# A change to a kernel

A Trainium2 kernel in raw Bass. Each change is traced through the code before it is run; then its result is given, and at the end why.

## The inputs

From the reference program:

~~~python
D_MODEL = 1024
BATCH = 1
SEQ = 256
DEPTH = 2
HEAD_DIM = 64
GROUP_HEADS = 4
GROUP_WIDTH = GROUP_HEADS * HEAD_DIM
N_GROUPS = 4
MIX_WIDTH = N_GROUPS * GROUP_WIDTH
ROPE_THETA = 10000.0
EPS = 1e-6
Q_BLOCK = 128
NEG = -1e30
MLA_Q_RANK = 192
MLA_KV_RANK = 128
MLA_NOPE = 64
MLA_ROPE = 32
MLA_V = 64
MLA_QK = MLA_NOPE + MLA_ROPE
SWA_KV_HEADS = 2
WINDOW = 128
MOBA_BLOCK = 256
MOBA_TOPK = 3
D_FF = 2816
CONV_WIDTH = 3
PLE_DIM = 256
SB_COLS = 3 * GROUP_WIDTH
MLA_COLS = MLA_Q_RANK + MLA_KV_RANK + MLA_ROPE
SWA_COLS = GROUP_WIDTH + 2 * SWA_KV_HEADS * HEAD_DIM
MOBA_COLS = 3 * GROUP_WIDTH
OFF_SB = 0
OFF_MLA = OFF_SB + SB_COLS
OFF_SWA = OFF_MLA + MLA_COLS
OFF_MOBA = OFF_SWA + SWA_COLS
N_IN = OFF_MOBA + MOBA_COLS
kernel_name = 'hybrid_parallel_head_groups_block'
_drawn_inputs = setup_inputs
def setup_inputs(seed: int = 0) -> dict:
    key = jax.random.key(seed)
    ks = jax.random.split(key, 32)
    f32 = jnp.float32
    def nrm(k, shape, fan_in):
        return jax.random.normal(k, shape, f32) * (fan_in ** -0.5)
    def gain(k, shape):
        return 1.0 + 0.05 * jax.random.normal(k, shape, f32)
    L = DEPTH
    return {
        'x': jax.random.normal(ks[0], (BATCH, SEQ, D_MODEL), f32),
        'p': jax.random.normal(ks[1], (DEPTH, BATCH, SEQ, PLE_DIM), f32),
        'positions': jnp.tile(jnp.arange(SEQ, dtype=jnp.int32)[None, :], (BATCH, 1)),
        'attn_norm': gain(ks[2], (L, D_MODEL)),
        'w_in': nrm(ks[3], (L, D_MODEL, N_IN), D_MODEL),
        'mla_q_norm': gain(ks[4], (L, MLA_Q_RANK)),
        'mla_w_uq': nrm(ks[5], (L, MLA_Q_RANK, GROUP_HEADS * MLA_QK), MLA_Q_RANK),
        'mla_kv_norm': gain(ks[6], (L, MLA_KV_RANK)),
        'mla_w_ukv': nrm(ks[7], (L, MLA_KV_RANK, GROUP_HEADS * (MLA_NOPE + MLA_V)), MLA_KV_RANK),
        'mla_q_gain': gain(ks[8], (L, MLA_QK)),
        'mla_k_gain': gain(ks[9], (L, MLA_QK)),
        'swa_q_gain': gain(ks[10], (L, HEAD_DIM)),
        'swa_k_gain': gain(ks[11], (L, HEAD_DIM)),
        'swa_sinks': 0.5 * jax.random.normal(ks[12], (L, GROUP_HEADS), f32),
        'moba_q_gain': gain(ks[13], (L, HEAD_DIM)),
        'moba_k_gain': gain(ks[14], (L, HEAD_DIM)),
        'group_norm': gain(ks[15], (L, MIX_WIDTH)),
        'w_o': nrm(ks[16], (L, MIX_WIDTH, D_MODEL), MIX_WIDTH * 2 * DEPTH),
        'ffn_norm': gain(ks[17], (L, D_MODEL)),
        'w_up': nrm(ks[18], (L, D_MODEL, 2 * D_FF), D_MODEL),
        'conv_w': nrm(ks[19], (L, CONV_WIDTH, 2 * D_FF), CONV_WIDTH),
        'conv_b': 0.01 * jax.random.normal(ks[20], (L, 2 * D_FF), f32),
        'w_down': nrm(ks[21], (L, D_FF, D_MODEL), D_FF * 2 * DEPTH),
        'ple_proj': nrm(ks[22], (L, PLE_DIM, D_MODEL), PLE_DIM * 2 * DEPTH),
        'ple_gate': nrm(ks[23], (L, D_MODEL, D_MODEL), D_MODEL),
    }
def setup_inputs(seed=0):
    import zlib
    import numpy as np
    out = dict(_drawn_inputs(seed))
    spreads = {}
    factors = {'mla_q_norm': 4.667,
     'mla_q_gain': 4.278,
     'mla_k_gain': 4.526,
     'swa_q_gain': 4.066,
     'swa_k_gain': 4.485,
     'swa_sinks': 64.0,
     'moba_q_gain': 4.8,
     'moba_k_gain': 4.567,
     'conv_b': 8.0}
    for name, (base, spread) in spreads.items():
        noise = np.random.default_rng([zlib.crc32(name.encode()), seed]).standard_normal(out[name].shape)
        drawn = base * np.exp(spread * noise) if base else spread * noise
        out[name] = __import__('jax').numpy.asarray(drawn.astype(out[name].dtype))
    for name, factor in factors.items():
        out[name] = (out[name] * factor).astype(out[name].dtype)
    return out
~~~

## The kernel

This version passes the check below. Parts that the changes do not touch are left out, as marked.

~~~python
from contextlib import ExitStack
import numpy as np
import concourse.bass as bass
from concourse import mybir
F32 = mybir.dt.float32
F32R = mybir.dt.float32r
BF16 = mybir.dt.bfloat16
I32 = mybir.dt.int32
ALU = mybir.AluOpType
ACT = mybir.ActivationFunctionType
AX = mybir.AxisListType
P = 128
D = 1024
SEQ = 256
DEPTH = 2
TT = SEQ // P
KT = D // P
H = 4
HD = 64
GW = H * HD
# ... lines 21 to 23 left out
QR, KVR = 192, 128
# ... lines 25 to 27 left out
FT = DFF // P
# ... lines 29 to 41 left out
RING = 3
DEEP = 6
# ... lines 44 to 49 left out
WO_ROWS = [(0, 2), (2, 2), (6, 1), (7, 1), (4, 2)]
GATE_ROWS = [(0, 2), (2, 2), (4, 2), (6, 1), (7, 1)]
U_WO = len(WIN_PARTS)
U_PROJ = U_WO + len(WO_ROWS)
U_FFN = U_PROJ + 1
STEPS = FT // 2
LOOP_FROM = 3
# ... lines 57 to 63 stand in the diff
U_LOOP = unit_gate(LOOP_FROM)
U_AFTER = U_LOOP + 6 * LOOPS
U_GATE = U_AFTER + 2
UNITS = U_GATE + len(GATE_ROWS)
assert UNITS % DEEP == 0 and LOOPS * 2 + LOOP_FROM == STEPS
MAGIC = 1.5 * 2.0 ** 23
TWO_PI = [6.28125, 0.0019353071693331003, 1.0253691153482577e-11]
SLOT = 2048
COLS = ([n * w for _, w, _, n in WIN_PARTS] + [n * D for _, n in WO_ROWS]
# ... lines 73 to 79 left out
ST_L = _cols(8)
# ... lines 81 to 91 left out
ST_ALL = _at[0]
GROUP_ORDER = [SB, MLA, MOBA, SWA]
PER_LAYER = {
    "x_squared": 8, "roots": 12, "hn_ready": 8, "xT_ready": 12, "hT_act": 2, "hT_dve": 2,
    "xT_high": 12, "xT_low": 12, "pr_ready": 6, "squared": 7, "sums_ready": 4, "ssk_ready": 1,
    "lat_done": 2, "lat_T": 2, "cT_ready": 2, "mla_up": 2, "mla_up_ready": 4, "v_ready": 6,
    "mla_qk": 2, "mla_T": 2, "mT_ready": 4, "conv_T": 1, "conv_ready": 1, "moba_qk": 1,
    "moba_T": 2, "mobaT_ready": 2, "swa_qk": 1, "swa_T": 2, "swaT_ready": 2, "sbT_ready": 2,
# ... lines 100 to 106 stand in the diff
    "x_done": 4, "tables": 1, "sg_landed": 16, "uq_landed": 16, "uq2_landed": 16,
    "ukv_landed": 16, "conv_landed": 16, "p_landed": 16, "ng_landed": 16, "gain_landed": 16,
}
PAIRED = (0, 2, 1, 3)
GROUPED = (0, 1, 2, 3)
PART_BANKS = (5, 4, 6)
PART_COLS = (slice(512, 1024), slice(0, 512), slice(1024, 1536))
PARTS = 3
AT_START, AT_MIDDLE, AT_GATE = (4, 5, 6, 7), (5, 6, 4, 7), (0, 1, 2, 3)
PROJ_BANKS = (5, 6, 7, 4)
# ... lines 117 to 121 left out
def build(nc, x_in, p_in, positions, w_in, w_uq, w_ukv, norm_gains, small_gains, w_o, w_up,
          conv_rows, w_down, ple_proj, ple_gate, out):
    with ExitStack() as ctx:
        def sb(name, shape, dt=F32):
            return ctx.enter_context(nc.sbuf_tensor(name, shape, dt))
        def sem(name):
            return ctx.enter_context(nc.semaphore(name))
        with nc.sbuf_tensor("raw", [P, DEEP, SLOT], F32) as raw:
            pass
        wl = sb("wl", [P, DEEP, SLOT], F32R)
        wh = sb("wh", [P, RING, SLOT], F32R)
        x = sb("x", [P, TT, D])
        hn = sb("hn", [P, TT, D])
        hT = sb("hT", [P, KT, SEQ])
        hT_h = sb("hT_h", [P, KT, SEQ], F32R)
        hT_l = sb("hT_l", [P, KT, SEQ], F32R)
        gT_h = sb("gT_h", [P, 2, 2, SEQ], F32R)
        gT_l = sb("gT_l", [P, 2, 2, SEQ], F32R)
        pT = sb("pT", [P, 2, SEQ])
        ng = sb("ng", [P, 3 * D])
        sg = sb("sg", [P, S_ALL])
        uq = sb("uq", [P, 2, H * QK])
        ukv = sb("ukv", [P, H * 2 * HD])
        p_sb = sb("p_sb", [P, TT, PLE])
# ... lines 146 to 178 left out
        ps = ctx.enter_context(nc.psum_tensor("ps", [P, 8, 512], F32))
# ... lines 180 to 193 left out
        w_used = sem("w_used")
# ... lines 195 to 201 left out
        F = {name: sem(name) for name in PER_LAYER}
# ... lines 203 to 212 left out
        def unit_done(eng, layer, u, turn=0):
            eng.wait_ge(w_used, turn * 6 + (layer * UNITS + u + 1 + RING))
# ... lines 215 to 222 left out
        def _(sp):
            for t in range(TT):
                sp.dma_start(x[:, t, :], x_in[0, t * P:(t + 1) * P, :]).then_inc(x_landed[t], 16)
            for layer in range(DEPTH):
                base = before(layer)
                def load(src, u, turn=0):
                    slot, k = u % DEEP, src.shape[1]
                    if layer or u >= DEEP:
                        sp.wait_ge(w_used, turn * 6 + (layer * UNITS + u - DEEP + 1 + RING))
# ... lines 232 to 267 left out
        def _(pool):
# ... lines 269 to 271 left out
            for j in range(HD // 2):
                freq = float(np.float32(ROPE_THETA ** (-2.0 * j / HD)))
                last = pool.memset(inv_freq[:, j:j + 1], freq)
            last.then_inc(consts_made, 1)
# ... lines 276 to 284 left out
            def chained(ins):
                steps[0] += 1
                ins.then_inc(pool_step, 1)
                pool.wait_ge(pool_step, steps[0])
            def mean(a, n, width):
                return pool.tensor_scalar(stat(a, n), stat(a, n), 1.0 / width, EPS, ALU.mult,
                                          ALU.add)
            def inverse_root(a, n):
                return pool.tensor_tensor(stat(a + n, n), stat(a, n), neg_half[:, 0:n], ALU.pow)
            for layer in range(DEPTH):
                base = before(layer)
                def low(u, turn=0):
                    slot, n = u % DEEP, COLS[u]
                    pool.wait_ge(h_made, turn * 6 + highs(layer, u))
                    pool.tensor_tensor(wl[:, slot, 0:n], raw[:, slot, 0:n],
                                       wh[:, u % RING, 0:n].bitcast(F32), ALU.subtract
                                       ).then_inc(ffn_l_made, 1)
                def x_root(n, t):
# ... lines 303 to 306 left out
                    pool.tensor_tensor(stat(ST_X + 6 + t), stat(ST_X + 4 + t), neg_half[:, 0:1],
                                       ALU.pow).then_inc(F["roots"], 1)
                def group_root(n):
                    pool.wait_ge(F["group_sq"], base["group_sq"] + TT * (n + 1))
                    chained(mean(ST_G + 4 * n, TT, GW))
                    inverse_root(ST_G + 4 * n, TT).then_inc(F["roots"], 1)
                def query_scale(rs, r, width):
                    pool.tensor_scalar(stat(rs, 8).rearrange("p (t h) -> p t h", t=TT), r,
                                       width ** -0.5, 0.0, ALU.mult, ALU.add
                                       ).then_inc(F["roots"], 1)
                def heads_root(a, kh, rs, n):
                    m = TT * (H + kh)
                    pool.wait_ge(F["sums_ready"], base["sums_ready"] + n)
# ... lines 320 to 325 left out
                def make_tables():
                    for i, c in enumerate((S_SWAQ, S_SWAK, S_MOBAQ, S_MOBAK)):
                        def gain(a, n):
                            return sg[:, a:a + n].unsqueeze(1).broadcast_to([P, TT, n])
                        for o, table, g in (
                                (gc[:, i], rope_c[:], gain(c, HD)),
                                (gs[:, i, :, 0:32], rope_s[:, :, 0:32], gain(c + 32, 32)),
# ... lines 333 to 346 stand in the diff
                                           .broadcast_to([P, TT, H]), ALU.add))
                chained(mean(ST_M, 16, QK))
                chained(inverse_root(ST_M, 16))
# ... lines 350 to 357 left out
                pool.wait_ge(F["hn_ready"], base["hn_ready"] + 8)
# ... lines 359 to 369 left out
        def _(act):
# ... lines 371 to 390 left out
            for layer in range(DEPTH):
                base = before(layer)
                def high(u, turn=0):
                    slot, n = u % DEEP, COLS[u]
                    act.wait_ge(raw_landed[slot],
                                (turn * (6 // DEEP) + (layer * (UNITS // DEEP) + u // DEEP + 1)) * 16)
                    last = u - RING
                    while last in WHOLE:
                        last -= RING
                    act.wait_ge(w_used, turn * 6 + (layer * UNITS + last + 1 + RING))
                    act.activation(wh[:, u % RING, 0:n], raw[:, slot, 0:n], ACT.Copy
                                   ).then_inc(h_made, 1)
                def x_high(n, banks):
                    for k in range(4):
                        t, half = divmod(k, 2)
                        act.wait_ge(F["xT_ready"], base["xT_ready"] + n + k + 1)
                        if n == 0 and t == 1:
                            act.wait_ge(F["hT_dve"], base["hT_dve"] + half + 1)
# ... lines 409 to 411 left out
                def copied(dst, src, ready, n, done, **kw):
                    if ready == "unit":
                        unit_done(act, layer, n)
                    else:
                        act.wait_ge(F[ready], base[ready] + n)
                    act.activation(dst, src, ACT.Copy, **kw).then_inc(F[done], 1)
                def exps(g, rs, den, order=PAIRED):
# ... lines 419 to 422 left out
                    for part in range(PARTS):
                        act.wait_ge(F["softmax_bias"], base["softmax_bias"] + PARTS * g + part + 1)
                        cols = range(ST_ALL)[part_heads(order, part)]
# ... lines 426 to 434 left out
                def group_squares(n):
                    c = GROUP_ORDER[n] * GW
                    act.wait_ge(F["group_out"], base["group_out"] + n + 1)
                    for t in range(TT):
                        act.activation(junk(t), hn[:, t, c:c + GW], ACT.Square,
                                       accum_out=stat(ST_G + 4 * n + t)
                                       ).then_inc(F["group_sq"], 1)
                def junk(t):
# ... lines 443 to 449 stand in the diff
                    act.wait_ge(F["xT_ready"], base["xT_ready"] + half + 1)
                    act.activation(hT[:, 4 * half:4 * half + 4, 0:P],
                                   ps[:, AT_START[half], :].rearrange("p (k n) -> p k n", k=4),
                                   ACT.Copy).then_inc(F["hT_act"], 1)
                x_high(0, AT_START)
# ... lines 455 to 467 left out
                    act.activation(rot[:, t, 0:MLA_COLS], pr[:, 0, t, 0:MLA_COLS], ACT.Square
                                   ).then_inc(F["squared"], 1)
                high(3)
                copied(qkT_sb[:, 0:2, :], ps[:, 2, :].rearrange("p (k n) -> p k n", k=2),
                       "unit", M_SB_Q, "sbT_ready", scale=HD ** -0.5)
                copied(pT[:], ps[:, 6, :].rearrange("p (k n) -> p k n", k=2), "p_T", 1, "pT_ready")
                high(4)
                for t in range(TT):
                    copied(cT[:, :, t * P:(t + 1) * P],
                           ps[:, 4 + t, 0:384].rearrange("p (k n) -> p k n", k=3),
                           "lat_T", 1 + t, "cT_ready")
                copied(qkT_sb[:, 2:4, :], ps[:, 3, :].rearrange("p (k n) -> p k n", k=2),
                       "unit", M_SB_K, "sbT_ready")
                high(5)
                act.dma_start(ng[:, D:3 * D], norm_gains[layer, D:3 * D].partition_broadcast(P)
                              ).then_inc(F["ng_landed"], 16)
                if layer + 1 < DEPTH:
                    act.wait_ge(F["hn_ready"], base["hn_ready"] + 4)
# ... lines 486 to 492 left out
                act.wait_ge(F["sums_ready"], base["sums_ready"] + 1)
# ... lines 494 to 513 left out
                for b in range(3):
                    c = slice(b * 512, (b + 1) * 512)
# ... lines 516 to 527 stand in the diff
                        copied(mT[0:QK, a, :, t * P:(t + 1) * P],
                               ps[0:QK, a, :].rearrange("p (k n) -> p k n", k=H),
                               "mla_T", 1 + t, "mT_ready")
                high(10)
                for b in range(3):
                    c = slice(b * 512, (b + 1) * 512)
                    act.wait_ge(F["sb_minus"], base["sb_minus"] + b + 1)
                    act.activation(sb_e[:, c], ps[:, 4 + b, :], ACT.Exp
                                   ).then_inc(F["sb_probs"], 1)
# ... lines 537 to 558 left out
                for t in range(TT):
                    copied(qkT_swa[:, :, t * P:(t + 1) * P],
                           ps[:, 2 + t, 0:384].rearrange("p (k n) -> p k n", k=3),
                           "swa_T", 1 + t, "swaT_ready")
                exps(1, RS_MOBA, DENS[1])
                group_mix(1)
                high(13)
                group_squares(2)
# ... lines 567 to 572 stand in the diff
                high(U_FFN)
                def pp_out(n):
                    copied(pp[n], ps[:, PROJ_BANKS[n], :], *(
                        ("proj_done", n + 1) if n < 3 else ("unit", U_PROJ)), "pp_ready")
# ... lines 577 to 590 left out
                def mlp(s, par, this, u, turn=0):
# ... lines 592 to 594 left out
                    if not (isinstance(s, int) and s < 2):
                        act.wait_ge(F["g_low"], base["g_low"] + s - 1)
# ... lines 597 to 605 left out
                    act.activation(cv[par][:, 0:2, :], cv[par][:, 0:2, :], ACT.Silu
                                   ).then_inc(F["silu"], 1)
                    act.wait_ge(F["prod"], base["prod"] + s + 1)
                    if not (isinstance(s, int) and s < 2):
                        unit_done(act, layer, this + 2, turn)
                    act.activation(gT_h[:, par], cv[par][:, 0:2, :], ACT.Copy
                                   ).then_inc(F["g_high"], 1)
# ... lines 613 to 625 left out
                for b in range(4):
                    t, c = quarter(b)
                    if b < 3:
                        act.wait_ge(F["gate_ready"], base["gate_ready"] + b + 1)
# ... lines 630 to 638 left out
        def _(pe):
            pe.sem_inc(w_used, RING)
            pe.wait_ge(consts_made, 12)
            for layer in range(DEPTH):
                base = before(layer)
                def unit(u, turn=0):
                    if u in WHOLE:
                        pe.wait_ge(raw_landed[u % DEEP],
                                   (layer * (UNITS // DEEP) + u // DEEP + 1) * 16)
                    elif u < U_FFN:
                        pe.wait_ge(l_made, lows(layer, u))
                    else:
                        pe.wait_ge(ffn_l_made, turn * 6 + ffn_lows(layer, u))
                    return u % DEEP, u % RING
                def split_product(dst, a_h, a_l, b_h, b_l, start, stop):
                    pe.matmul(dst, a_h, b_h, start=start, stop=False, skip_group_check=True)
# ... lines 655 to 676 stand in the diff
                        for k in range(KT):
                            c = slice(k * 256 + j * P, k * 256 + (j + 1) * P)
                            mm = split_product(ps[:, bank, j * 256:(j + 1) * 256],
# ... lines 680 to 687 stand in the diff
                        pe.wait_ge(F[ready[0]], base[ready[0]] + ready[1] + k + 1)
                        for j in range(4):
                            c = (4 * half + j) * P
                            mm = pe.transpose(ps[:, banks[k], j * P:(j + 1) * P],
                                              src[:, t, c:c + P], ident[:])
                        mm.then_inc(F["xT_ready"], 1)
                def wide(u, n, k0, act_h, act_l, first, last, name=None, turn=0, split=None):
                    slot, high = unit(u, turn)
                    for b in range(4):
                        t, half = divmod(b, 2)
                        tok = slice(t * P, (t + 1) * P)
                        if split is not None and half == 0:
                            pe.wait_ge(F["xT_low"], base["xT_low"] + split + 2 * t + 2)
                        for k in range(n):
                            c = slice(k * D + half * 512, k * D + half * 512 + 512)
                            mm = split_product(ps[:, b, :],
                                               act_h[:, k0 + k, tok], act_l[:, k0 + k, tok],
                                               wh[:, high, c], wl[:, slot, c],
                                               first and k == 0, last and k == n - 1)
                        if b < 3 and name:
                            mm.then_inc(F[name], 1)
                    mm.then_inc(w_used, 1)
                def scores(g, q, k, prev_mask, order=PAIRED):
                    def tile_0(heads):
                        for h in heads:
                            o = ps[:, 4, h * P:(h + 1) * P]
                            pe.matmul(o, q(h)[:, 0:P], k(h)[:, 0:P], start=(h == 0), stop=False,
                                      skip_group_check=True)
                            mm = pe.matmul(o, ident_b[:], causal[:], start=False, stop=True,
                                           skip_group_check=True)
# ... lines 718 to 742 left out
                def pv(g, v, bank, order=PAIRED):
                    for part in range(PARTS):
# ... lines 745 to 751 left out
                        for i, h in enumerate(order[part:part + 2]):
                            for k in range(TT):
                                c = PART_COLS[part].start + i * 256 + k * P
                                mm = pe.matmul(ps[:, bank, 256 + h * HD:256 + (h + 1) * HD],
                                               pt[:, c:c + P], v(h, k), start=(k == 0),
                                               stop=(k == TT - 1), skip_group_check=True)
# ... lines 758 to 766 stand in the diff
                for a in range(4):
                    mm = pe.transpose(ps[:, 7, a * 44:a * 44 + 44], conv_raw[:, a, :],
# ... lines 769 to 775 left out
                mm.then_inc(F["p_T"], 1)
# ... lines 777 to 783 left out
                pe.wait_ge(F["uq_landed"], base["uq_landed"] + 16)
                pe.wait_ge(F["uq2_landed"], base["uq2_landed"] + 16)
                pe.wait_ge(F["ukv_landed"], base["ukv_landed"] + 16)
                pe.wait_ge(F["cT_ready"], base["cT_ready"] + 2)
                pe.wait_ge(F["conv_ready"], base["conv_ready"] + 1)
                pe.wait_ge(F["pT_ready"], base["pT_ready"] + 1)
                for t in range(TT):
                    tok = slice(t * P, (t + 1) * P)
                    o = ps[:, 4 + 2 * t, 0:H * QK]
                    pe.matmul(o, cT[:, 0, tok], uq[:, 0, :], start=True, stop=False)
                    pe.matmul(o, cT[0:QR - P, 1, tok], uq[0:QR - P, 1, :], start=False, stop=True)
                    pe.matmul(ps[:, 5 + 2 * t, :], cT[:, 2, tok], ukv[:], start=True, stop=True
# ... lines 796 to 801 left out
                for b in range(2):
                    for j in range(2):
# ... lines 804 to 807 left out
                        mm = pe.matmul(o[:, 0:P], ident_b[:], above[:], start=False, stop=True,
                                       skip_group_check=True)
                    mm.then_inc(F["sb_z"], 1)
                for i, h in enumerate(PAIRED):
# ... lines 812 to 816 left out
                    mm = pe.matmul(o, ident_b[:], above[:], start=False, stop=True,
                                   skip_group_check=True)
# ... lines 819 to 835 left out
                pe.wait_ge(F["sb_soft"], base["sb_soft"] + 3)
                for b in range(2):
# ... lines 838 to 846 left out
                    mm.then_inc(F["sb_minus"], 1)
                pe.matmul(ps[:, 6, :], neg_tri[:], sb_sp[:, 1024:1536], start=False, stop=True,
                          skip_group_check=True).then_inc(F["sb_minus"], 1)
                project(M_SWA_KV, (2, 3), 256)
                pe.wait_ge(F["sb_probs"], base["sb_probs"] + 3)
# ... lines 852 to 862 left out
                def group_T(n):
                    g = GROUP_ORDER[n]
                    pe.wait_ge(F["group_done"], base["group_done"] + n + 1)
                    for k in range(2):
                        for t in range(TT):
                            mm = pe.transpose(
# ... lines 869 to 898 stand in the diff
                for t in range(TT):
                    for j in range(4):
# ... lines 901 to 908 left out
                pe.wait_ge(F["mix_low"], base["mix_low"] + 1)
# ... lines 910 to 914 left out
                for t in range(TT):
                    for j in range(3):
# ... lines 917 to 931 stand in the diff
                   GROUPED)
                project_out(2)
                project_out(3)
                def project_p(n):
                    slot, _ = unit(U_PROJ)
                    t, half = divmod(n, 2)
                    for k in range(2):
                        c = slice(k * D + half * 512, k * D + half * 512 + 512)
                        mm = pe.matmul(ps[:, PROJ_BANKS[n], :], pT[:, k, t * P:(t + 1) * P],
                                       raw[:, slot, c], start=k == 0, stop=k == 1)
                    if n < 3:
                        mm.then_inc(F["proj_done"], 1)
                    else:
                        mm.then_inc(w_used, 1)
                project_p(0)
                project_p(1)
                group_T(3)
                pe.wait_ge(F["mix_ready"], base["mix_ready"] + 4)
# ... lines 950 to 953 left out
                def up(s, par, u, turn=0, first=False):
                    for half in range(2):
                        slot, high = unit(u + half, turn)
# ... lines 957 to 968 left out
                        mm.then_inc(w_used, 1)
                def down(s, par, u, first=False, last=False, turn=0):
                    pe.wait_ge(F["g_low"], base["g_low"] + s + 1)
# ... lines 972 to 984 left out
                down(STEPS - 2, 1, U_AFTER)
# ... lines 986 to 994 stand in the diff
            rope_steps = [0]
# ... lines 996 to 1000 left out
            def chained(ins):
                steps[0] += 1
                ins.then_inc(dve_step, 1)
                dve.wait_ge(dve_step, steps[0])
# ... lines 1005 to 1023 left out
            def rope_tables():
# ... lines 1025 to 1027 left out
                for a in range(2):
                    dve.tensor_copy(rope_c32[:, :, a * 16:(a + 1) * 16], rope_c[:, :, 0:32:2])
                    last = dve.tensor_copy(rope_s32[:, :, a * 16:(a + 1) * 16],
                                           rope_s[:, :, a * 32:(a + 1) * 32:2])
                last.then_inc(rope_done, 1)
                dve.wait_ge(rope_done, 1)
            for layer in range(DEPTH):
                base = before(layer)
                def norm(n):
                    for i in range(4):
                        t, c = quarter(i)
                        dve.wait_ge(F["roots"], base["roots"] + 10 * n + t + 1)
                        g = ng[:, n * D + c.start:n * D + c.stop]
                        stt(hn[:, t, c], x[:, t, c], stat(ST_X + 6 + t), g, ALU.mult, ALU.mult
                            ).then_inc(F["hn_ready"], 1)
                def x_low(n, banks):
                    for k in range(4):
# ... lines 1045 to 1047 left out
                        tt(hT_l[o], ps[:, banks[k], :].rearrange("p (k n) -> p k n", k=4),
                           hT_h[o].bitcast(F32), ALU.subtract).then_inc(F["xT_low"], 1)
                def rotate(i, c, n):
# ... lines 1051 to 1053 left out
                    src, r, o = view(pr[:, 1]), view(rot), view(tmp2)
                    last = tt(r, src, gc[:, i].unsqueeze(2).broadcast_to([P, TT, n, HD]), ALU.mult)
                    for a in range(2):
                        last = tt(o[:, :, :, a * w:(a + 1) * w],
# ... lines 1058 to 1061 left out
                def rotated(kh, name):
                    if kh == H:
                        tt(rot[:], rot[:], tmp2, ALU.add).then_inc(F[name], 1)
# ... lines 1065 to 1073 left out
                def low(u):
                    slot, n = u % DEEP, COLS[u]
                    dve.wait_ge(h_made, highs(layer, u))
                    tt(wl[:, slot, 0:n], raw[:, slot, 0:n], wh[:, u % RING, 0:n].bitcast(F32),
                       ALU.subtract).then_inc(l_made, 1)
                def group_low(n):
                    g = GROUP_ORDER[n]
                    dve.wait_ge(F["mix_ready"], base["mix_ready"] + n + 1)
                    tt(hT_l[:, 2 * g:2 * g + 2, :], ps[:, 7, :].rearrange("p (k n) -> p k n", k=2),
                       hT_h[:, 2 * g:2 * g + 2, :].bitcast(F32), ALU.subtract
                       ).then_inc(F["mix_low"], 1)
# ... lines 1085 to 1099 left out
                def row_max(g, rs, order=PAIRED, sinks=None):
                    if g:
                        dve.wait_ge(F["probs_ready"], base["probs_ready"] + 8 * g)
                    for part in range(PARTS):
                        heads = part_heads(order, part)
                        def col(a):
# ... lines 1106 to 1121 left out
                        tt(col(SNK), sink, col(MX), ALU.subtract).then_inc(F["sink_arg"], 1)
# ... lines 1123 to 1140 left out
                def group_norm(n):
                    dve.wait_ge(F["roots"], base["roots"] + 7 + n)
                    c = GROUP_ORDER[n] * GW
                    for t in range(TT):
                        last = stt(hn[:, t, c:c + GW], hn[:, t, c:c + GW],
                                   stat(ST_G + 4 * n + 2 + t),
                                   ng[:, G_GROUP + c:G_GROUP + c + GW], ALU.mult, ALU.mult)
                    last.then_inc(F["group_done"], 1)
                dve.wait_ge(F["gain_landed"], base["gain_landed"] + 16)
                norm(0)
                for half in range(2):
                    dve.wait_ge(F["xT_ready"], base["xT_ready"] + 2 + half + 1)
                    dve.tensor_copy(hT[:, 4 * half:4 * half + 4, P:SEQ],
                                    ps[:, AT_START[2 + half], :].rearrange("p (k n) -> p k n", k=4)
                                    ).then_inc(F["hT_dve"], 1)
# ... lines 1156 to 1162 left out
                for a, c, w in ((ST_L, 0, QR), (ST_L + 2, QR, KVR), (ST_PE, QR + KVR, PE_DIM)):
                    last = dve.tensor_reduce(stat(a, 2), rot[:, :, c:c + w], AX.X, ALU.add)
                sums_made(last, 1)
                def rope32(o, src, scratch, shape):
# ... lines 1167 to 1173 left out
                    for a in range(2):
                        last = tt(two[(*at, slice(a * 16, a * 16 + 16))],
# ... lines 1176 to 1186 left out
                dve.wait_ge(F["roots"], base["roots"] + 3)
                for t in range(TT):
                    for j, (c, w, g) in enumerate(((0, QR, S_QN), (QR, KVR, S_KVN))):
                        v = pr[:, 0, t, c:c + w]
                        last = stt(v, v, stat(ST_L + 4 + 2 * j + t), sg[:, g:g + w], ALU.mult,
                                   ALU.mult)
                    last.then_inc(F["lat_done"], 1)
                dve.wait_ge(F["conv_T"], base["conv_T"] + 1)
                dve.tensor_copy(conv[:], ps[:, 7, 0:176].rearrange("p (a n) -> p a n", a=4)
                                ).then_inc(F["conv_ready"], 1)
                low(4)
                low(5)
                dve.wait_ge(F["squared"], base["squared"] + 5)
                dve.tensor_reduce(stat(ST_M, 8),
                                  rot[:, :, 0:H * QK].rearrange("p t (h n) -> p t h n", n=QK),
# ... lines 1202 to 1212 left out
                dve.wait_ge(F["roots"], base["roots"] + 4)
# ... lines 1214 to 1222 left out
                low(6)
                low(7)
                for b in range(3):
                    c = slice(b * 512, (b + 1) * 512)
# ... lines 1227 to 1237 stand in the diff
                low(9)
                low(10)
                dve.wait_ge(F["pv_ready"], base["pv_ready"] + 1)
                dve.tensor_copy(group_cols(hn, 0),
# ... lines 1242 to 1244 left out
                head_sums(ST_S, 2, tmp2, 4)
                keys_scaled(ST_S, 2, 6)
# ... lines 1247 to 1259 stand in the diff
                probs_out(1)
                divided(2, 7, DENS[1], 3)
# ... lines 1262 to 1273 stand in the diff
                        if b < 3:
                            dve.wait_ge(F[name], base[name] + b + 1)
                        else:
                            unit_done(dve, layer, unit)
                        tt(x[:, t, c], x[:, t, c], ps[:, b, :], ALU.add).then_inc(F[done], 1)
# ... lines 1279 to 1281 left out
                def mlp(s, par):
# ... lines 1283 to 1292 left out
                    dve.wait_ge(F["silu"], base["silu"] + s + 1)
                    dve.wait_ge(F["conv_done"], base["conv_done"] + s * 4 + 4)
                    g = cv[par][:, 0:2, :]
                    tt(g, g, cv[par][:, 2:4, :], ALU.mult).then_inc(F["prod"], 1)
                    dve.wait_ge(F["g_high"], base["g_high"] + s + 1)
                    tt(gT_l[:, par], g, gT_h[:, par].bitcast(F32), ALU.subtract
                       ).then_inc(F["g_low"], 1)
# ... lines 1300 to 1306 left out
                for b in range(4):
# ... lines 1308 to 1312 left out
                    tt(x[:, t, c], x[:, t, c], hn[:, t, c], ALU.add).then_inc(F["x_done"], 1)
# ... lines 1314 to 1339 left out
~~~

## The check

Each version is built for the chip and then run in the instruction-level simulator with its race detector on. The run must end, and the outputs must be finite and agree with the reference within bounds. A version can fail by a data race, a semaphore race, a deadlock, NaN or inf, wrong values, a read of memory that it has not written, or a refusal by the build. The simulator fills memory that was never written with NaN and refuses most reads of bytes that still belong to an earlier tile. The race detector takes semaphore waits and drains, with what follows from them, as order. Queue order serves between TensorE's matmuls and transposes, except in the row-tile case below; on another engine it does not order a compute instruction's write after an earlier compute instruction's read, whatever the distance. It also counts as data races, when nothing orders them, two engines on one PSUM bank and 32-partition quadrant, reads included; two matmuls from different row tiles of one tiling mode into one bank and quadrant; and two Pool instructions in which different Q7 cores both read or both write the same 16 partitions, the cores being counted from each operand's start partition. A wait on an engine's compute instruction covers its earlier compute instructions. Most reads of SBUF or PSUM bytes last written under another tensor's name are refused, padding included.

## Change 1, to the kernel above

~~~diff
--- before.py
+++ after.py
@@ -57,7 +57,7 @@
 LOOPS = (STEPS - LOOP_FROM) // 2
 def unit_gate(s):
     return U_FFN + 2 * s + max(s - 2, 0)
-WHOLE = (M_MLA_A, M_MLA_B, U_PROJ - 1, U_PROJ)
+WHOLE = (M_MLA_A, M_MLA_B, U_PROJ)
 LOWS = [0]
 for _u in range(U_FFN):
     LOWS.append(LOWS[-1] + (_u not in WHOLE))
@@ -100,7 +100,7 @@
     "scores_ready": 9, "half_scores": 3, "half_z": 1, "softmax_bias": 9, "sink_arg": 3,
     "sink_exp": 1, "probs_ready": 24, "probs_T": 9, "pt_ready": 9, "pv_ready": 4,
     "group_out": 4, "group_sq": 8, "group_done": 4, "sb_z": 3, "sb_abs": 3, "sb_exp": 3,
-    "sb_log": 3, "sb_soft": 3, "sb_minus": 3, "sb_probs": 3, "groups_T": 4, "mix_ready": 4, "mix_low": 3,
+    "sb_log": 3, "sb_soft": 3, "sb_minus": 3, "sb_probs": 3, "groups_T": 4, "mix_ready": 4, "mix_low": 4,
     "wo_done": 3, "x_mid": 4, "tap2": 4 * STEPS, "tap1": 4 * STEPS, "conv_done": 4 * STEPS,
     "silu": STEPS, "prod": STEPS, "g_high": STEPS, "g_low": STEPS, "p_T": 1, "pT_ready": 1,
     "proj_done": 3, "pp_ready": 4, "down_done": 3, "x_mlp": 4, "gate_ready": 3, "sigmoid": 4, "ple_term": 4,
@@ -333,14 +333,14 @@
                                 (gs[:, i, :, 32:64], rope_s[:, :, 32:64], gain(c, 32))):
                             last = pool.tensor_tensor(o, table, g, ALU.mult)
                     last.then_inc(F["tables"], 1)
+                pool.wait_ge(F["sums_ready"], base["sums_ready"] + 1)
+                mean(ST_L, 2, QR)
+                chained(mean(ST_L + 2, 2, KVR))
+                inverse_root(ST_L, 4).then_inc(F["roots"], 1)
                 if layer == 0:
                     pool.wait_ge(F["sg_landed"], base["sg_landed"] + 16)
                     pool.wait_ge(rope_done, 1)
                     make_tables()
-                pool.wait_ge(F["sums_ready"], base["sums_ready"] + 1)
-                mean(ST_L, 2, QR)
-                chained(mean(ST_L + 2, 2, KVR))
-                inverse_root(ST_L, 4).then_inc(F["roots"], 1)
                 pool.wait_ge(F["sums_ready"], base["sums_ready"] + 2)
                 ssk = stat(ST_M + 8, 8).rearrange("p (t h) -> p t h", t=TT)
                 chained(pool.tensor_tensor(ssk, ssk, stat(ST_PE, 2).unsqueeze(2)
@@ -443,7 +443,7 @@
                     return lat[:, 768 + t * GW:768 + (t + 1) * GW]
                 def group_mix(n):
                     g = GROUP_ORDER[n]
-                    copied((hT if n == 3 else hT_h)[:, 2 * g:2 * g + 2, :],
+                    copied(hT_h[:, 2 * g:2 * g + 2, :],
                            ps[:, 7, :].rearrange("p (k n) -> p k n", k=2),
                            "groups_T", n + 1, "mix_ready")
                 for half in range(2):
@@ -516,12 +516,12 @@
                     act.wait_ge(F["sb_exp"], base["sb_exp"] + b + 1)
                     act.activation(sb_e[:, c], sb_e[:, c], ACT.Ln, bias=1.0
                                    ).then_inc(F["sb_log"], 1)
-                high(8)
                 for t in range(TT):
                     copied(pr[:, 1, t, :], ps[:, 2 + t, :], "unit", M_MOBA_K, "pr_ready")
                 act.wait_ge(F["pr_ready"], base["pr_ready"] + 4)
                 act.wait_ge(F["sums_ready"], base["sums_ready"] + 2)
                 act.activation(rot[:], pr[:, 1], ACT.Square).then_inc(F["squared"], 1)
+                high(8)
                 high(9)
                 for t in range(TT):
                     for a in range(2):
@@ -567,6 +567,7 @@
                 exps(2, RS_SWA, DENS[2], GROUPED)
                 act.wait_ge(F["sink_arg"], base["sink_arg"] + PARTS)
                 act.activation(stat(SNK, 8), stat(SNK, 8), ACT.Exp).then_inc(F["sink_exp"], 1)
+                high(14)
                 group_mix(2)
                 group_squares(3)
                 group_mix(3)
@@ -655,22 +656,26 @@
                     pe.matmul(dst, a_h, b_l, start=False, stop=False, skip_group_check=True)
                     return pe.matmul(dst, a_l, b_h, start=False, stop=stop,
                                      skip_group_check=True)
-                def project(u, banks, col, quarters=None):
+                def project_tile(u, t, banks, col, quarters=None):
                     (slot, high), (_, w, k0, n) = unit(u), WIN_PARTS[u]
+                    if quarters is not None:
+                        name = ("hT_act", "hT_dve")[t]
+                        pe.wait_ge(F[name], base[name] + quarters + 1)
+                    for i in range(n):
+                        k, c, tok = k0 + i, slice(i * w, (i + 1) * w), slice(t * P, (t + 1) * P)
+                        o = ps[:, banks[t], col:col + w]
+                        if u in WHOLE:
+                            mm = pe.matmul(o, hT[:, k, tok], raw[:, slot, c], start=k == 0,
+                                           stop=k == KT - 1, skip_group_check=True)
+                        else:
+                            mm = split_product(o, hT_h[:, k, tok], hT_l[:, k, tok],
+                                               wh[:, high, c], wl[:, slot, c], k == 0,
+                                               k == KT - 1)
+                    if t == TT - 1:
+                        mm.then_inc(w_used, 1)
+                def project(u, banks, col):
                     for t in range(TT):
-                        if quarters is not None:
-                            pe.wait_ge(F[("hT_act", "hT_dve")[t]], base[("hT_act", "hT_dve")[t]] + quarters + 1)
-                        for i in range(n):
-                            k, c, tok = k0 + i, slice(i * w, (i + 1) * w), slice(t * P, (t + 1) * P)
-                            o = ps[:, banks[t], col:col + w]
-                            if u in WHOLE:
-                                mm = pe.matmul(o, hT[:, k, tok], raw[:, slot, c], start=k == 0,
-                                               stop=k == KT - 1, skip_group_check=True)
-                            else:
-                                mm = split_product(o, hT_h[:, k, tok], hT_l[:, k, tok],
-                                                   wh[:, high, c], wl[:, slot, c], k == 0,
-                                                   k == KT - 1)
-                    mm.then_inc(w_used, 1)
+                        project_tile(u, t, banks, col)
                 def project_T(u, bank):
                     slot, high = unit(u)
                     for j in range(2):
@@ -680,8 +685,8 @@
                                                wh[:, high, c], wl[:, slot, c], hT_h[:, k, :],
                                                hT_l[:, k, :], k == 0, k == KT - 1)
                     mm.then_inc(w_used, 1)
-                def x_T(src, banks, ready, free=None):
-                    for k in range(4):
+                def x_T(src, banks, ready, free=None, quarters=range(4)):
+                    for k in quarters:
                         t, half = divmod(k, 2)
                         if free and half == 0:
                             pe.wait_ge(F[free], base[free] + 2 * t + 2)
@@ -758,9 +763,12 @@
                     mm.then_inc(F["pv_ready"], 1)
                 def head(qkT, pair, h):
                     return qkT[(h % 2) * HD:(h % 2) * HD + HD, pair + h // 2, :]
-                x_T(hn, AT_START, ("hn_ready", 0))
-                project(M_MLA_A, (0, 1), 0, quarters=0)
-                project(M_MLA_B, (0, 1), 0, quarters=1)
+                x_T(hn, AT_START, ("hn_ready", 0), quarters=(0, 1))
+                project_tile(M_MLA_A, 0, (0, 1), 0, quarters=0)
+                x_T(hn, AT_START, ("hn_ready", 0), quarters=(2, 3))
+                project_tile(M_MLA_B, 0, (0, 1), 0, quarters=1)
+                project_tile(M_MLA_A, 1, (0, 1), 0, quarters=0)
+                project_tile(M_MLA_B, 1, (0, 1), 0, quarters=1)
                 pe.wait_ge(F["conv_landed"], base["conv_landed"] + 16)
                 pe.wait_ge(F["xT_low"], base["xT_low"] + 4)
                 project_T(M_SB_Q, 2)
@@ -869,30 +877,36 @@
                                 ps[:, 7, k * 256 + t * P:k * 256 + (t + 1) * P],
                                 hn[:, t, g * GW + k * P:g * GW + (k + 1) * P], ident[:])
                     mm.then_inc(F["groups_T"], 1)
-                def project_out(n, between=None, free=None):
+                def project_out(n, banks=range(4)):
                     k0, m = WO_ROWS[n]
                     last = n == len(WO_ROWS) - 1
                     slot, high = unit(U_WO + n)
-                    for b in range(4):
+                    for b in banks:
                         t, half = divmod(b, 2)
-                        if between and b == between[0]:
-                            between[1]()
-                        if free and b == free[0]:
-                            pe.wait_ge(F[free[1]], base[free[1]] + free[2])
-                        for k in range(m):
-                            c = slice(k * D + half * 512, k * D + half * 512 + 512)
-                            tok = slice(t * P, (t + 1) * P)
-                            if last:
-                                mm = pe.matmul(ps[:, b, :], hT[:, k0 + k, tok], raw[:, slot, c],
+                        cols = [slice(k * D + half * 512, k * D + half * 512 + 512)
+                                for k in range(m)]
+                        tok = slice(t * P, (t + 1) * P)
+                        if last and b == 0:
+                            for k, c in enumerate(cols):
+                                pe.matmul(ps[:, b, :], hT_h[:, k0 + k, tok], wh[:, high, c],
+                                          start=False, stop=False, skip_group_check=True)
+                                pe.matmul(ps[:, b, :], hT_h[:, k0 + k, tok], wl[:, slot, c],
+                                          start=False, stop=False, skip_group_check=True)
+                            pe.wait_ge(F["mix_low"], base["mix_low"] + 4)
+                            for k, c in enumerate(cols):
+                                mm = pe.matmul(ps[:, b, :], hT_l[:, k0 + k, tok], wh[:, high, c],
                                                start=False, stop=k == m - 1,
                                                skip_group_check=True)
-                            else:
+                        else:
+                            for k, c in enumerate(cols):
                                 mm = split_product(ps[:, b, :], hT_h[:, k0 + k, tok],
                                                    hT_l[:, k0 + k, tok], wh[:, high, c],
-                                                   wl[:, slot, c], n == 0 and k == 0, False)
+                                                   wl[:, slot, c], n == 0 and k == 0,
+                                                   last and k == m - 1)
                         if last and b < 3:
                             mm.then_inc(F["wo_done"], 1)
-                    mm.then_inc(w_used, 1)
+                    if b == 3:
+                        mm.then_inc(w_used, 1)
                 pe.wait_ge(F["mT_ready"], base["mT_ready"] + 4)
                 scores(0, lambda h: mT[0:QK, 0, h, :], lambda h: mT[0:QK, 1, h, :], None)
                 pe.wait_ge(F["moba_qk"], base["moba_qk"] + 1)
@@ -917,15 +931,20 @@
                         mm = pe.transpose(ps[:, 2 + t, j * P:(j + 1) * P],
                                           pr[:, 1, t, j * P:(j + 1) * P], ident[:])
                     mm.then_inc(F["swa_T"], 1)
-                project_out(0, between=(3, lambda: group_T(1)), free=(2, "swaT_ready", 2))
+                project_out(0, (0, 1))
+                pe.wait_ge(F["swaT_ready"], base["swaT_ready"] + 2)
+                project_out(0, (2,))
+                group_T(1)
+                project_out(0, (3,))
                 probs_T(1)
                 pe.wait_ge(F["mix_low"], base["mix_low"] + 2)
                 pv(1, lambda h, k: v_moba[:, k, h * HD:(h + 1) * HD], 7)
                 scores(2, lambda h: qkT_swa[(h // 2) * HD:(h // 2) * HD + HD, h % 2, :],
                        lambda h: qkT_swa[(h // 2) * HD:(h // 2) * HD + HD, 2, :], above,
                        GROUPED)
-                project_out(1)
+                project_out(1, (0, 1, 2))
                 group_T(2)
+                project_out(1, (3,))
                 probs_T(2)
                 pe.wait_ge(F["mix_low"], base["mix_low"] + 3)
                 pv(2, lambda h, k: v_swa[:, k, (h // 2) * HD:(h // 2 + 1) * HD], 7,
@@ -986,9 +1005,25 @@
                 down(STEPS - 1, 0, U_AFTER + 1, last=True)
                 x_T(x, AT_GATE, ("x_mlp", 0))
                 for n, (k, m) in enumerate(GATE_ROWS):
-                    last = n == len(GATE_ROWS) - 1
-                    wide(U_GATE + n, m, k, hT_h, hT_l, n == 0, last,
-                         name="gate_ready" if last else None, split=8 if n == 0 else None)
+                    if n < 2:
+                        wide(U_GATE + n, m, k, hT_h, hT_l, n == 0, False,
+                             split=8 if n == 0 else None)
+                for b in range(4):
+                    t, half = divmod(b, 2)
+                    tok = slice(t * P, (t + 1) * P)
+                    for n, (k0, m) in enumerate(GATE_ROWS):
+                        if n < 2:
+                            continue
+                        slot, high = unit(U_GATE + n)
+                        for k in range(m):
+                            c = slice(k * D + half * 512, k * D + half * 512 + 512)
+                            mm = split_product(ps[:, b, :], hT_h[:, k0 + k, tok],
+                                               hT_l[:, k0 + k, tok], wh[:, high, c],
+                                               wl[:, slot, c], False, k0 + k == KT - 1)
+                        if b == 3:
+                            mm.then_inc(w_used, 1)
+                    if b < 3:
+                        mm.then_inc(F["gate_ready"], 1)
         @block.vector
         def _(dve):
             tt, stt, ts = dve.tensor_tensor, dve.scalar_tensor_tensor, dve.tensor_scalar
@@ -1227,11 +1262,11 @@
                     dve.wait_ge(F["sb_log"], base["sb_log"] + b + 1)
                     stt(sb_sp[:, c], ps[:, 4 + b, :], 0.0, sb_e[:, c], ALU.max, ALU.add
                         ).then_inc(F["sb_soft"], 1)
-                low(8)
                 dve.wait_ge(F["squared"], base["squared"] + 6)
                 head_sums(ST_B, H, rot, 3)
                 dve.wait_ge(F["tables"], base["tables"] + 1)
                 rotate(2, 0, H)
+                low(8)
                 keys_scaled(ST_B, H, 5)
                 chained(rotate(3, GW, H))
                 rotated(H, "moba_qk")
@@ -1247,13 +1282,13 @@
                 dve.wait_ge(F["ng_landed"], base["ng_landed"] + 16)
                 group_norm(0)
                 row_max(0, RS_MLA)
-                low(11)
                 dve.wait_ge(F["moba_T"], base["moba_T"] + 2)
                 rotate(0, 0, H)
                 chained(rotate(1, GW, 2))
                 probs_out(0)
                 rotated(2, "swa_qk")
                 divided(1, 7, DENS[0], 2)
+                low(11)
                 row_max(1, RS_MOBA)
                 low(12)
                 group_norm(1)
@@ -1262,12 +1297,14 @@
                 row_max(2, RS_SWA, GROUPED, S_SINK)
                 low(13)
                 group_norm(2)
+                low(14)
                 probs_out(2)
                 dve.wait_ge(F["probs_ready"], base["probs_ready"] + 24)
                 dve.wait_ge(F["sink_exp"], base["sink_exp"] + 1)
                 chained(tt(stat(DENS[2], 8), stat(DENS[2], 8), stat(SNK, 8), ALU.add))
                 divided(3, 7, DENS[2], 4)
                 group_norm(3)
+                group_low(3)
                 def add_to_x(name, unit, done):
                     for b in range(4):
                         t, c = quarter(b)
~~~

### Trace

1. Hunks in diff order.
 - `WHOLE` loses `U_PROJ - 1`, so that unit now has a high and a low part (`wh`, `wl`, `h_made`, `l_made`).
 - `mix_low` goes from 3 to 4.
 - Pool: the `ST_L` roots move ahead of `make_tables`.
 - ACT: `group_mix` always writes `hT_h`; `high(8)` moves behind the squares; `high(14)` is new.
 - PE: `project_tile`; `x_T` takes `quarters`; the start is interleaved over banks 0, 1 and 4 to 7.
 - PE: `project_out` is rewritten on banks 0 to 3, and `group_T(2)` moves ahead of bank 3 of `project_out(1)`.
 - PE: the last three gate units go bank by bank.
 - DVE: `low(8)` and `low(11)` move; `low(14)` and `group_low(3)` are new.

2. Numbering. Four projections of 768, 352, 512 and 768 columns in slots of 2048 give ten input units: eight of 256 columns and two halves of MLA. So `U_WO` = 10, `U_PROJ` = 15 and `U_FFN` = 16. STEPS = 11, LOOPS = 4, `U_LOOP` = 23, `U_AFTER` = 47, `U_GATE` = 49, `UNITS` = 54, and 54 % 6 = 0. `high(14)` and `low(14)` are the last w_o unit. `LOWS` follows `WHOLE`. The bodies of `highs`, `lows` and `ffn_lows` are left out.

3. Ring for unit 14: `wh[14 % 3 = 2]`. `last` = 11, not in `WHOLE`, so ACT waits w_used >= 11 + 1 + 3 = 15 in layer 0. PE raises that in `project_out(1, (3,))` through `if b == 3`. The next user of ring slot 2 is unit 17, whose `last` is 14 and no longer skipped; it waits for 18. Unit 18 skips 15 and waits on 12. Overwriting is ordered.

4. Bytes for unit 14: `raw` and `wl` overlay each other, slot 2. Is raw data read after `wl` takes the bytes? ACT reads raw, `low(14)` waits on `h_made`, DVE overwrites as `wl`, and PE now reads `wl[:, slot, c]`. Unit 15 stays in `WHOLE`, and `project_p` reads `raw` in slot 3. The reload for unit 20 waits for unit 14's w_used. Each name matches its last writer.

5. Can `high(14)` close a cycle? It needs PE past `group_T(2)` and bank 3 of unit 11. `group_T(2)` needs group_done 3, from `group_norm(2)`, which stands before `low(14)` on DVE. Its root needs `group_squares(2)`, which ACT issues before `exps(2)`. `low(13)` needs `high(13)`, which waits only on unit 10. DVE then reaches `low(14)`, and ACT has already taken scores, sink and unit 11. `group_mix(2)` follows, then mix_low 3, which PE awaits only before `pv(2)`. No edge returns. The body holding `group_low(2)` is left out; wherever it lies, it follows mix_ready 3, which does not need PE's later wait.

6. `group_T(2)` writes all of bank 7. `group_done` 3 implies MOBA's output was divided out of that bank. `pv(1)` already followed mix_low 2, so group 1's readers are finished. The bank is free.

7. Group 3 is SWA, rows 4 and 5. `group_mix(3)` fills `hT_h[:, 4:6]`, then `group_low(3)` waits mix_ready 4 and reads bank 7 and `hT_h`. In `project_out(4)`, bank 0 issues h·h and h·l after the printed mix_ready wait, then waits mix_low 4 before h_l·w_h. Banks 1 to 3 follow that wait. All three products occur for k = 0 and 1; only the final one has `stop`. `start=False` keeps the earlier sums from units 10 to 13.

8. `PROJ_BANKS[2]` = 7. Could `project_p(2)` write bank 7 while `group_low(3)` reads it? Mix_ready 4 no longer covers that DVE read; mix_low 4 does. If `project_out(4)` comes first, its wait closes this. The four lines after the printed mix_ready wait are left out, so the position is not visible. w_used order requires unit 14 before the increment of unit 15, which places `project_out(4)` before `project_p(3)`, but it does not fix `project_p(2)`. No printed line shows a fault.

9. `project_out` pieces: unit 10 runs (0, 1), the swaT_ready wait, 2, `group_T(1)`, then 3, exactly the former order. Only b = 3 increments w_used. Wo_done comes from banks 0 to 2 of the last call: three increments, matching the count.

10. Start: k = 0, 1 transpose to banks 4, 5 after hn_ready 1, 2. A's t = 0 waits hT_act 1 and writes bank 0. Then banks 6, 7; B's t = 0 waits hT_act 2. Then A and B at t = 1 wait hT_dve 1 and 2. A's w_used comes before B's. In layer 1, is bank 0 still being read as gate output? hn_ready 2 follows the x root of t = 0, hence x after its gate terms in banks 0 and 1. Bank 1 is first written still later. Closed. `hT_h` overwrites by `x_high` follow xT_ready, a later PE instruction than every gate matmul, and matmuls complete in program order by the Trainium skill's TensorE page.

11. Gate: units 49 and 50 run whole. Units 51, 52, 53 must be resident together: `wh` slots 0, 1, 2 and `wl` slots 3, 4, 5. Their highs wait on units 48, 49, 50, all finished before. Bank 0 takes rows 4, 5, 6, 7 and raises gate_ready 1; banks 1 and 2 do likewise. In bank 3, w_used rises after each unit, the last after row 7. ACT reading bank 0 while PE writes bank 1 touches different banks. Layer 1's unit 3 reload waits for unit 51, which nothing in the gate needs.

12. `high(8)` now follows the copy that awaits `M_MOBA_K`. Is that unit number 8? The numbering tuple is left out. MOBA Q and K occupy banks 2 and 3 until this copy, and SWA_KV is later projected at `(2, 3), 256`. The pattern `high(3)` then SB_Q, `high(4)` then SB_K, suggests `M_MOBA_K` = 6, with SWA units 7 and 8. `low(7)` precedes on DVE. `low(8)` after `rotate(2, 0, H)` then waits for an ACT instruction with no missing input.

13. `low(11)` moves behind `divided(1, ...)`. PE needs unit 11 only after `scores(2)`, whereas `divided(1)` needs `pv(0)`. The moved rotations keep the `moba_T` wait, and the chained waits remain.

14. Pool: `ST_L` uses sums_ready 1 as before. The second `mean` is chained and covers the first. `make_tables` keeps sg_landed and rope_done, and `tables` still guards DVE's `rotate(2, 0, H)`. Both root and table instructions start at partition 0, so each Q7 core stays on its own partitions.

15. The riskiest new access is `group_low(3)` on bank 7 against the later projection; `pe.wait_ge(F["mix_low"], base["mix_low"] + 4)` closes it when `project_out(4)` leads. No printed line yields a fault, so a pass is expected, with residual risk in the left-out calls and count helpers.

Verdict before the run: it passes the check (chance of passing: 82 in 100).

### Result

The version passed the check. It also gave the right result on a Trainium2 chip.

## Why change 1 passed

A near version deadlocked:

~~~text
DeadlockException: Deadlock detected!
simulate(): machine quiescent with 23 timeline(s) still parked — deadlock:
  core 0 I-2497: parked on SemWait { wait: SyncWait { sync_type: semaphore, id: 173, ant_name: Some("mix_low"), wait_mode: sem_ge_imm, wait_value: Some(3), wait_reg: None }, receive_overhead_ns: 12 }
  core 0 I-444: parked on SemWait { wait: SyncWait { sync_type: semaphore, id: 162, ant_name: Some("group_sq"), wait_mode: sem_ge_imm, wait_value: Some(8), wait_reg: None }, receive_overhead_ns: 35 }
[cut]
~~~

From that version to this one (the hunks that bear on the fault; 6 others are left out):

~~~diff
--- before.py
+++ after.py
@@ -58,5 +58,5 @@
 def unit_gate(s):
     return U_FFN + 2 * s + max(s - 2, 0)
-WHOLE = (M_MLA_A, M_MLA_B)
+WHOLE = (M_MLA_A, M_MLA_B, U_PROJ)
 LOWS = [0]
 for _u in range(U_FFN):
@@ -570,5 +569,4 @@
                 act.activation(stat(SNK, 8), stat(SNK, 8), ACT.Exp).then_inc(F["sink_exp"], 1)
                 high(14)
-                high(15)
                 group_mix(2)
                 group_squares(3)
@@ -1306,5 +1299,4 @@
                 group_norm(2)
                 low(14)
-                low(15)
                 probs_out(2)
                 dve.wait_ge(F["probs_ready"], base["probs_ready"] + 24)
~~~

The easiest place to break is the new `high(14)`, which stands ahead of `group_mix(2)` on ACT. Unit 14 uses `wh` slot 2 and waits for `w_used` 11 + 1 + 3 = 15 in layer 0. PE reaches that in `project_out(1, (3,))`, before its wait for `mix_low` 3, so ACT goes on.

The near version also put `high(15)` there, with `U_PROJ` absent from `WHOLE`. Its `last` is 12, so it waits for `w_used` 16. Only `project_out(2)` gives that, behind `pe.wait_ge(F["mix_low"], base["mix_low"] + 3)` and `pv(2)`. The third `mix_low` needs `mix_ready` 3 from `group_mix(2)`, queued behind `high(15)`.

The message names the `mix_low` 3 wait, and a `group_sq` 8 wait that fits `group_root(3)` on Pool: `group_squares(3)` is also behind `high(15)`. ACT's own wait on `w_used` is likely among the cut lines.

Here `WHOLE = (M_MLA_A, M_MLA_B, U_PROJ)` lets PE read `raw` for unit 15 with no high or low part. The next ring conversion, `high(U_FFN)`, comes after both group mixes. The deciding rule comes from the code's wait formula and each engine's printed order.

The trace in hindsight. The forecast was right. Step 5 decided it, with step 3's count: unit 14 needs `w_used` 15, reached before PE's wait for `mix_low` 3. Step 15 names `group_low(3)` as riskiest, but the near run shows the slot wait ahead of `group_mix(2)` was the tight place.

Step 13 is false in "The moved rotations": `low(11)` moves and the rotations stay. The numbers of steps 2 and 3 recount correctly.

Step 12 guessed that `M_MOBA_K` is 6. Step 8 rested on the left-out lines after the `mix_ready` 4 wait, and step 5 on the unseen place of `group_low(2)`. The pass settles for the simulator that none of these hides a race or deadlock; the chip's right result is separate evidence.

To carry over. When a weight conversion is added ahead of a copy on an in-order engine, compute which unit's `w_used` it waits for and check that the matmul engine finishes that unit before its own wait on what the copy leads to. Repeat this for each further unit, since the next one can need a unit behind that wait.
